# Rescheduling of the expert-retrieval work (one-hot building, gate scaling, retrieval, top-k pair selection) across the six-tile steps of the PEER loop

A Trainium2 kernel in raw Bass, reviewed for correctness before it was run.

## The reference

~~~python
import math
import jax, jax.numpy as jnp
from jax import lax
import numpy as np
D_MODEL = 1024
BATCH = 1
SEQ = 512
DEPTH = 1
NSA_HEADS = 8
NSA_KV_HEADS = 2
HEAD_DIM = 64
NSA_WIDTH = NSA_HEADS * HEAD_DIM
KV_WIDTH = NSA_KV_HEADS * HEAD_DIM
POOL_WIDTH = D_MODEL - NSA_WIDTH
POOL_GROUPS = 4
POOL_GROUP_DIM = POOL_WIDTH // POOL_GROUPS
POOL_WINDOWS = (2, 4, 8, 16)
N_GATES = 3 * NSA_HEADS
IN_WIDTH = NSA_WIDTH + 6 * KV_WIDTH + N_GATES + POOL_WIDTH
CMP_BLOCK = 32
CMP_STRIDE = 16
CMP_HIDDEN = 256
SLC_BLOCK = 64
SLC_COUNT = 16
WINDOW = 512
Q_BLOCK = 128
NEG = -1e30
FORCE = 1e6
N_BUCKETS = 32
MAX_DISTANCE = 128
PEER_HEADS = 8
PEER_KEYS = 128
PEER_EXPERTS = PEER_KEYS * PEER_KEYS
PEER_QDIM = 256
PEER_TOPK = 16
TOKEN_CHUNK = 128
ALPHA = (2 * DEPTH) ** 0.25
BETA = (8 * DEPTH) ** -0.25
LN_EPS = 1e-5
kernel_name = "nsa_pool_peer_hybrid_deepnorm"
def layer_norm(x, g, b):
    xf = x.astype(jnp.float32)
    mu = jnp.mean(xf, axis=-1, keepdims=True)
    var = jnp.mean(jnp.square(xf - mu), axis=-1, keepdims=True)
    return ((xf - mu) * lax.rsqrt(var + LN_EPS)).astype(x.dtype) * g + b
def rel_bucket(dist):
    dist = jnp.maximum(dist, 0)
    max_exact = N_BUCKETS // 2
    large = max_exact + (jnp.log(jnp.maximum(dist, 1).astype(jnp.float32) / max_exact)
                         / math.log(MAX_DISTANCE / max_exact)
                         * (N_BUCKETS - max_exact)).astype(jnp.int32)
    large = jnp.minimum(large, N_BUCKETS - 1)
    return jnp.where(dist < max_exact, dist, large)
def compress(k_raw, pe, w1, w2):
    B, T, G, dh = k_raw.shape
    n_cmp = (T - CMP_BLOCK) // CMP_STRIDE + 1
    idx = jnp.arange(n_cmp)[:, None] * CMP_STRIDE + jnp.arange(CMP_BLOCK)[None, :]
    blocks = k_raw[:, idx] + pe[None, None, :, None, :]
    flat = blocks.transpose(0, 3, 1, 2, 4).reshape(B, G, n_cmp, CMP_BLOCK * dh)
    return jax.nn.gelu(flat @ w1, approximate=False) @ w2
def nsa_attention(q, k_cmp, v_cmp, k_slc, v_slc, k_win, v_win, rel_table):
    B, G, R, T, dh = q.shape
    n_cmp = k_cmp.shape[2]
    n_slc = T // SLC_BLOCK
    k_sel = min(SLC_COUNT, n_slc)
    scale = dh ** -0.5
    cmp_start = jnp.arange(n_cmp) * CMP_STRIDE
    cmp_end = cmp_start + CMP_BLOCK - 1
    slc_start = jnp.arange(n_slc) * SLC_BLOCK
    overlap = ((cmp_start[:, None] <= slc_start[None, :] + SLC_BLOCK - 1)
               & (cmp_end[:, None] >= slc_start[None, :])).astype(jnp.float32)
    pad_k = jnp.pad(k_win, ((0, 0), (0, 0), (WINDOW, 0), (0, 0)))
    pad_v = jnp.pad(v_win, ((0, 0), (0, 0), (WINDOW, 0), (0, 0)))
    tab_g = rel_table.reshape(N_BUCKETS, G, R).transpose(1, 0, 2)
    g_idx = jnp.arange(G)[None, :, None, None]
    b_idx = jnp.arange(B)[:, None, None, None]
    j_idx = jnp.arange(n_slc)
    n_win = Q_BLOCK + WINDOW
    def head_bias(bucket):
        bias = rel_table[bucket]
        return bias.reshape(bucket.shape + (G, R)).transpose(2, 3, 0, 1).astype(jnp.float32)
    def block(qb):
        q0 = qb * Q_BLOCK
        qblk = lax.dynamic_slice_in_dim(q, q0, Q_BLOCK, axis=3)
        t = q0 + jnp.arange(Q_BLOCK)
        s = jnp.einsum('bgrqd,bgnd->bgrqn', qblk, k_cmp).astype(jnp.float32) * scale
        s = s + head_bias(rel_bucket(t[:, None] - cmp_end[None, :]))
        valid = cmp_end[None, :] <= t[:, None]
        p_cmp = jax.nn.softmax(jnp.where(valid, s, NEG), axis=-1) * valid
        o_cmp = jnp.einsum('bgrqn,bgnd->bgrqd', p_cmp.astype(v_cmp.dtype), v_cmp)
        imp = jnp.einsum('bgrqn,nj->bgqj', p_cmp, overlap)
        cur = t // SLC_BLOCK
        forced = (j_idx[None, :] == 0) | (j_idx[None, :] == cur[:, None]) | (j_idx[None, :] == cur[:, None] - 1)
        imp = jnp.where(forced, FORCE, imp)
        imp = jnp.where(slc_start[None, :] <= t[:, None], imp, NEG)
        _, sel = lax.top_k(imp, k_sel)
        pos = (sel[..., None] * SLC_BLOCK + jnp.arange(SLC_BLOCK)).reshape(B, G, Q_BLOCK, k_sel * SLC_BLOCK)
        ks = k_slc[b_idx, g_idx, pos]
        vs = v_slc[b_idx, g_idx, pos]
        s = jnp.einsum('bgrqd,bgqkd->bgrqk', qblk, ks).astype(jnp.float32) * scale
        bias = tab_g[g_idx, rel_bucket(t[None, None, :, None] - pos)]
        s = s + jnp.moveaxis(bias, -1, 2).astype(jnp.float32)
        valid = (pos <= t[None, None, :, None])[:, :, None]
        p_slc = jax.nn.softmax(jnp.where(valid, s, NEG), axis=-1)
        o_slc = jnp.einsum('bgrqk,bgqkd->bgrqd', p_slc.astype(vs.dtype), vs)
        kw = lax.dynamic_slice_in_dim(pad_k, q0, n_win, axis=2)
        vw = lax.dynamic_slice_in_dim(pad_v, q0, n_win, axis=2)
        kpos = q0 - WINDOW + jnp.arange(n_win)
        dist = t[:, None] - kpos[None, :]
        s = jnp.einsum('bgrqd,bgkd->bgrqk', qblk, kw).astype(jnp.float32) * scale
        s = s + head_bias(rel_bucket(dist))
        valid = (dist >= 0) & (dist < WINDOW) & (kpos[None, :] >= 0)
        p_win = jax.nn.softmax(jnp.where(valid, s, NEG), axis=-1)
        o_win = jnp.einsum('bgrqk,bgkd->bgrqd', p_win.astype(vw.dtype), vw)
        return o_cmp, o_slc, o_win
    outs = lax.map(block, jnp.arange(T // Q_BLOCK))
    def to_bthd(o):
        return o.transpose(1, 0, 4, 2, 3, 5).reshape(B, T, G * R, dh)
    return to_bthd(outs[0]), to_bthd(outs[1]), to_bthd(outs[2])
def pool_mixer(z, w, scale):
    B, T, _ = z.shape
    zf = z.astype(jnp.float32).reshape(B, T, POOL_GROUPS, POOL_GROUP_DIM)
    c = jnp.pad(jnp.cumsum(zf, axis=1), ((0, 0), (1, 0), (0, 0), (0, 0)))
    t = jnp.arange(T)
    outs = []
    for gi, win in enumerate(POOL_WINDOWS):
        lo = jnp.maximum(t + 1 - win, 0)
        s = c[:, 1:, gi] - c[:, lo, gi]
        cnt = (t + 1 - lo).astype(jnp.float32)
        outs.append(s / cnt[None, :, None] - zf[:, :, gi])
    y = jnp.stack(outs, axis=2).astype(z.dtype)
    y = jnp.einsum('btgc,gcd->btgd', y, w).reshape(B, T, POOL_WIDTH)
    return y * scale
def peer(h, wq, subkeys, u, v):
    B, T, D = h.shape
    n = B * T
    xf = h.reshape(n, D)
    q = (xf @ wq).reshape(n, PEER_HEADS, 2, PEER_QDIM // 2)
    s1 = jnp.einsum('nhd,kd->nhk', q[:, :, 0], subkeys[0]).astype(jnp.float32)
    s2 = jnp.einsum('nhd,kd->nhk', q[:, :, 1], subkeys[1]).astype(jnp.float32)
    v1, i1 = lax.top_k(s1, PEER_TOPK)
    v2, i2 = lax.top_k(s2, PEER_TOPK)
    cand = (v1[..., :, None] + v2[..., None, :]).reshape(n, PEER_HEADS, PEER_TOPK * PEER_TOPK)
    cand_id = (i1[..., :, None] * PEER_KEYS + i2[..., None, :]).reshape(n, PEER_HEADS, PEER_TOPK * PEER_TOPK)
    sc, ci = lax.top_k(cand, PEER_TOPK)
    eid = jnp.take_along_axis(cand_id, ci, axis=-1)
    gate = jax.nn.softmax(sc, axis=-1)
    nc = n // TOKEN_CHUNK
    def chunk(args):
        xc, ec, gc = args
        act = jax.nn.gelu(jnp.einsum('cd,chkd->chk', xc, u[ec]).astype(jnp.float32), approximate=False)
        return jnp.einsum('chk,chkd->cd', (gc * act).astype(xc.dtype), v[ec])
    out = lax.map(chunk, (xf.reshape(nc, TOKEN_CHUNK, D),
                          eid.reshape(nc, TOKEN_CHUNK, PEER_HEADS, PEER_TOPK),
                          gate.reshape(nc, TOKEN_CHUNK, PEER_HEADS, PEER_TOPK)))
    return out.reshape(B, T, D)
def setup_inputs(seed: int = 0) -> dict:
    key = jax.random.key(seed)
    ks = jax.random.split(key, 24)
    nrm = jax.random.normal
    L, D = DEPTH, D_MODEL
    f = CMP_BLOCK * HEAD_DIM
    return {
        "x": nrm(ks[0], (BATCH, SEQ, D), jnp.float32),
        "w_in": nrm(ks[1], (L, D, IN_WIDTH), jnp.float32) * D ** -0.5,
        "rel_table": nrm(ks[2], (N_BUCKETS, NSA_HEADS), jnp.float32) * 0.5,
        "cmp_pe_k": nrm(ks[3], (L, CMP_BLOCK, HEAD_DIM), jnp.float32) * 0.1,
        "cmp_pe_v": nrm(ks[4], (L, CMP_BLOCK, HEAD_DIM), jnp.float32) * 0.1,
        "cmp_k_w1": nrm(ks[5], (L, f, CMP_HIDDEN), jnp.float32) * f ** -0.5,
        "cmp_k_w2": nrm(ks[6], (L, CMP_HIDDEN, HEAD_DIM), jnp.float32) * CMP_HIDDEN ** -0.5,
        "cmp_v_w1": nrm(ks[7], (L, f, CMP_HIDDEN), jnp.float32) * f ** -0.5,
        "cmp_v_w2": nrm(ks[8], (L, CMP_HIDDEN, HEAD_DIM), jnp.float32) * CMP_HIDDEN ** -0.5,
        "pool_w": nrm(ks[9], (L, POOL_GROUPS, POOL_GROUP_DIM, POOL_GROUP_DIM), jnp.float32) * POOL_GROUP_DIM ** -0.5,
        "pool_scale": 1.0 + 0.02 * nrm(ks[10], (L, POOL_WIDTH), jnp.float32),
        "w_out": nrm(ks[11], (L, D, D), jnp.float32) * (D ** -0.5) * BETA,
        "ln1_g": 1.0 + 0.02 * nrm(ks[12], (L, D), jnp.float32),
        "ln1_b": 0.02 * nrm(ks[13], (L, D), jnp.float32),
        "peer_wq": nrm(ks[14], (L, D, PEER_HEADS * PEER_QDIM), jnp.float32) * D ** -0.5,
        "peer_subkeys": nrm(ks[15], (L, 2, PEER_KEYS, PEER_QDIM // 2), jnp.float32) * (PEER_QDIM // 2) ** -0.5,
        "peer_u": nrm(ks[16], (L, PEER_EXPERTS, D), jnp.float32) * D ** -0.5,
        "peer_v": nrm(ks[17], (L, PEER_EXPERTS, D), jnp.float32) * BETA,
        "ln2_g": 1.0 + 0.02 * nrm(ks[18], (L, D), jnp.float32),
        "ln2_b": 0.02 * nrm(ks[19], (L, D), jnp.float32),
    }
def reference(x, w_in, rel_table, cmp_pe_k, cmp_pe_v, cmp_k_w1, cmp_k_w2, cmp_v_w1, cmp_v_w2,
              pool_w, pool_scale, w_out, ln1_g, ln1_b, peer_wq, peer_subkeys, peer_u, peer_v,
              ln2_g, ln2_b):
    B, T, _ = x.shape
    G, R = NSA_KV_HEADS, NSA_HEADS // NSA_KV_HEADS
    splits = np.cumsum([NSA_WIDTH] + [KV_WIDTH] * 6 + [N_GATES]).tolist()
    h = x
    for l in range(DEPTH):
        proj = h @ w_in[l]
        q, kc, vc, kslc, vslc, kwin, vwin, gates, z = jnp.split(proj, splits, axis=-1)
        q = q.reshape(B, T, G, R, HEAD_DIM).transpose(0, 2, 3, 1, 4)
        kv = lambda a: a.reshape(B, T, G, HEAD_DIM)
        k_cmp = compress(kv(kc), cmp_pe_k[l], cmp_k_w1[l], cmp_k_w2[l])
        v_cmp = compress(kv(vc), cmp_pe_v[l], cmp_v_w1[l], cmp_v_w2[l])
        heads = lambda a: kv(a).transpose(0, 2, 1, 3)
        o_cmp, o_slc, o_win = nsa_attention(q, k_cmp, v_cmp, heads(kslc), heads(vslc),
                                            heads(kwin), heads(vwin), rel_table)
        g = jax.nn.sigmoid(gates.astype(jnp.float32)).astype(x.dtype).reshape(B, T, 3, NSA_HEADS, 1)
        nsa_out = (g[:, :, 0] * o_cmp + g[:, :, 1] * o_slc + g[:, :, 2] * o_win).reshape(B, T, NSA_WIDTH)
        pool_out = pool_mixer(z, pool_w[l], pool_scale[l])
        mix = jnp.concatenate([nsa_out, pool_out], axis=-1) @ w_out[l]
        h = layer_norm(ALPHA * h + mix, ln1_g[l], ln1_b[l])
        ffn = peer(h, peer_wq[l], peer_subkeys[l], peer_u[l], peer_v[l])
        h = layer_norm(ALPHA * h + ffn, ln2_g[l], ln2_b[l])
    return h
_drawn_inputs = setup_inputs
def setup_inputs(seed=0):
    import zlib
    import numpy as np
    out = dict(_drawn_inputs(seed))
    spreads = {}
    factors = {'cmp_pe_k': 16.272, 'pool_scale': 2.671, 'ln2_g': 8.469, 'ln2_b': 8.28}
    for name, (base, spread) in spreads.items():
        noise = np.random.default_rng([zlib.crc32(name.encode()), seed]).standard_normal(out[name].shape)
        drawn = base * np.exp(spread * noise) if base else spread * noise
        out[name] = __import__('jax').numpy.asarray(drawn.astype(out[name].dtype))
    for name, factor in factors.items():
        out[name] = (out[name] * factor).astype(out[name].dtype)
    return out
~~~

## The kernel before

This version passed the check below.

Parts that the change does not touch are left out, as marked.

~~~python
from contextlib import ExitStack
import numpy as np
import concourse.bass as bass
from concourse import mybir
P = 128
T = 512
D = 1024
TT = T // P
KC = D // P
HEADS, GROUPS, DH = 8, 2, 64
PAIRS = HEADS // GROUPS
UNITS = GROUPS * TT
CMP_BLOCK, CMP_STRIDE, CMP_HIDDEN = 32, 16, 256
N_CMP = (T - CMP_BLOCK) // CMP_STRIDE + 1
N_BUCKETS, MAX_DISTANCE = 32, 128
NEG = -1e30
POOL_WINDOWS = (2, 4, 8, 16)
POOL_GROUPS = len(POOL_WINDOWS)
PAD = max(POOL_WINDOWS)
PEER_HEADS, SIDES, TOPK = 8, 2, 16
N_EXP = 128
ALPHA = 2 ** 0.25
LN_EPS = 1e-5
LOWEST, HIGHEST = -3.0e38, 3.0e38
ACT_SCALE = 16.0
W_SCALE = 128.0
GATE_SCALE = 256.0
UNSCALE = 1.0 / (ACT_SCALE * W_SCALE)
FREV = 640
RAW = 3
SPLIT = 3
STEP = 6
F32, F16, U32 = mybir.dt.float32, mybir.dt.float16, mybir.dt.uint32
ALU, ACTF = mybir.AluOpType, mybir.ActivationFunctionType
AX_X = mybir.AxisListType.X
PROJ = ["kc0", "kc1", "vc0", "vc1", "vslc", "vwin", "kslc", "kwin",
        "q0", "q1", "q2", "q3", "z0", "z1", "z2", "z3"]
N_PROJ = len(PROJ)
WOUT_CHUNKS = [4, 5, 6, 7, 0, 1, 2, 3]
FIRST_WOUT = N_PROJ
FIRST_WQ = FIRST_WOUT + KC
FIRST_U = FIRST_WQ + PEER_HEADS * SIDES
FIRST_V = FIRST_U + N_EXP
N_TILES = FIRST_V + N_EXP
Q_STRAIGHT = (PEER_HEADS * SIDES) % STEP
Q_LOOPS = (PEER_HEADS * SIDES) // STEP
V_LOOPS = (N_EXP - RAW) // STEP
AHEAD = SPLIT - 1
SEG_STEPS = 4
SEG = SEG_STEPS * STEP
SEG_TILES = SEG + 2
N_SEG = TT + 1
TOK_STEP = P // SEG_STEPS
GROUP = 4
STEP_GROUPS = TOK_STEP // GROUP
RING = 4
GROUPS_AT = [[0], [1], [2, 3], [4], [5], [6, 7]]
assert SEG * N_SEG + 2 * TT == N_EXP
SLC, WIN = range(2)
GATE_CMP = 0
def n_cmp(i):
    return (i + 1) * P // CMP_STRIDE - 1
def layer(nc, x, xT, stream, w_gates, rel, rel_neg, onehot, w1, w2k, w2v, pe_kv, pool_w, pool_scale,
          inv_cnt, row_ok, ln1_g, ln1_b, subkeys, ln2_g, ln2_b, eye, iota_h, iota16, out,
          frev_d, act_d, w_d, res_d):
    ctx, front, first, attn, peer, stage_a, stage_b = (ExitStack() for _ in range(7))
    def sb(name, shape, dt=F32, scope=ctx):
        return scope.enter_context(nc.sbuf_tensor(name, shape, dt))
    def sem(name):
        return ctx.enter_context(nc.semaphore(name))
    raw = sb("raw", [P, RAW, D])
    w_hi = sb("w_hi", [P, SPLIT, D], F16)
    w_lo = sb("w_lo", [P, SPLIT, D], F16)
    a_hi = sb("a_hi", [P, KC, T], F16)
    a_lo = sb("a_lo", [P, KC, T], F16)
    ident = sb("ident", [P, P])
    iota_t = sb("iota_t", [P, P], F16)
    iota16_t = sb("iota16_t", [P, TOPK])
    ln_stats = sb("ln_stats", [P, 2, 6])
    ln_mv = sb("ln_mv", [P, TT, 2])
    ln_rstd = sb("ln_rstd", [P, TT, 2])
    eps_t = sb("eps_t", [P, 1])
    xT_t = sb("xT_t", [P, KC, T], F32, first)
    w1_t = sb("w1_t", [P, 2, CMP_BLOCK // 2, CMP_HIDDEN], F32, first)
    rel_t = sb("rel_t", [N_BUCKETS + 1, HEADS], F32, first)
    onehot_t = sb("onehot_t", [N_BUCKETS + 1, FREV], F32, first)
    frev = sb("frev", [HEADS, FREV], F32, first)
    cmp_in = sb("cmp_in", [P, 2, GROUPS + 1, T // 2], F32, first)
    hid = sb("hid", [P, 2, 2, GROUPS, N_CMP], F32, first)
    hid_b = sb("hid_b", [P, 4], F32, first)
    w2k_t = sb("w2k_t", [P, 2, P], F32, first)
    w2v_t = sb("w2v_t", [P, 2, DH], F32, first)
    w_gates_t = sb("w_gates_t", [P, KC, 3 * HEADS], F32, first)
    first_end = nc.sbuf_base
    first.close()
    neg_x = sb("neg_x", [P, 2, 2, T], F32, attn)
    probs = sb("probs", [P, 2, 2, T], F32, attn)
    probsT = sb("probsT", [P, 2, 2, T], F32, attn)
    neg_max = sb("neg_max", [P, 2, 2], F32, attn)
    row_sum = sb("row_sum", [P, 2, 2], F32, attn)
    row_scale = sb("row_scale", [P, 2, 2, 2], F32, attn)
    neg_xc = sb("neg_xc", [P, TT, 32], F32, attn)
    probs_c = sb("probs_c", [P, TT, 32], F32, attn)
    probsT_c = sb("probsT_c", [N_CMP, GROUPS, T], F32, attn)
    neg_max_c = sb("neg_max_c", [P, TT], F32, attn)
    row_sum_c = sb("row_sum_c", [P, TT], F32, attn)
    row_scale_c = sb("row_scale_c", [P, 2, TT], F32, attn)
    attn_end = nc.sbuf_base
    attn.close()
    sb("front_gap", [P, (max(first_end, attn_end) - nc.sbuf_base + 3) // 4], F32, front)
    bias_all = sb("bias_all", [P, GROUPS, PAIRS, T], F32, front)
    bias_cur = sb("bias_cur", [P, GROUPS, T], F32, front)
    qT = sb("qT", [P, PAIRS, T], F32, front)
    q_cur = sb("q_cur", [P, T], F32, front)
    kT_slc = sb("kT_slc", [P, T], F32, front)
    kT_win = sb("kT_win", [P, T], F32, front)
    v_slc = sb("v_slc", [P, TT, P], F32, front)
    v_win = sb("v_win", [P, TT, P], F32, front)
    gates = sb("gates", [P, TT, 3, HEADS], F32, front)
    kT_cmp = sb("kT_cmp", [P, N_CMP], F32, front)
    v_cmp = sb("v_cmp", [N_CMP, GROUPS, DH], F32, front)
    zp = sb("zp", [P, POOL_GROUPS, PAD + T], F32, front)
    win = sb("win", [P, 2, PAD + T], F32, front)
    inv_t = sb("inv_t", [P, POOL_GROUPS, T], F32, front)
    pool_wt = sb("pool_wt", [P, POOL_GROUPS, P], F32, front)
    pool_sc = sb("pool_sc", [P, POOL_GROUPS], F32, front)
    pool_sc16 = sb("pool_sc16", [P, POOL_GROUPS], F32, front)
    row_ok_t = sb("row_ok_t", [P, 1], F32, front)
    c_hi = sb("c_hi", [P, KC, T], F16, front)
    c_lo = sb("c_lo", [P, KC, T], F16, front)
    lng = sb("lng", [P, D], F32, front)
    lnb = sb("lnb", [P, D], F32, front)
    res = sb("res", [P, TT, D], F32, front)
    front.close()
    w_buf = sb("w_buf", [P, N_EXP, 2, P], F32, peer)
    picks_v = sb("picks_v", [P, TT, PEER_HEADS, SIDES, TOPK], F32, stage_a)
    picks_i = sb("picks_i", [P, TT, PEER_HEADS, SIDES, TOPK], F32, stage_a)
    best_v = sb("best_v", [P, TOPK], F32, stage_a)
    best_i = sb("best_i", [P, TOPK], U32, stage_a)
    best_ab = sb("best_ab", [P, SIDES, TOPK], U32, stage_a)
    eq = sb("eq", [P, SIDES, TOPK, TOPK], F32, stage_a)
    cand, cand_r = eq[:, 0], eq[:, 1]
    score = sb("score", [P, PEER_HEADS, TOPK], F32, stage_a)
    gsum = sb("gsum", [P, 2, PEER_HEADS], F32, stage_a)
    pick3 = sb("pick3", [P, 3, PEER_HEADS, TOPK], F32, stage_a)
    pickT = sb("pickT", [P, 4, P], F32, stage_a)
    gate_h = sb("gate_h", [P, P], F16, stage_a)
    pick_cur = sb("pick_cur", [P, 2, TOK_STEP], F32, stage_a)
    gate_cur = sb("gate_cur", [P, TOK_STEP], F32, stage_a)
    oh2 = sb("oh2", [P, RING, GROUP, P], F16, stage_a)
    eq1 = sb("eq1", [P, RING, GROUP, P], F16, stage_a)
    oh1 = sb("oh1", [P, RING, 2, GROUP, P], F16, stage_a)
# ... lines 153 to 171 left out
    bank = [ctx.enter_context(nc.psum_tensor(f"bank{i}", [P, 512], F32)) for i in range(8)]
# ... lines 173 to 219 left out
    def _(sp):
# ... lines 221 to 273 left out
        def step(seg, st, m0=0):
            base = seg * SEG_TILES
            for k in range(STEP):
                next_tile(FIRST_U + base + k, st)
                if base + k > 0:
                    save_act(base + k - 1, st)
                elif m0:
                    save_act(base + k - 1, st)
                if seg in (2, 3) and k in (1, 2, 4, 5):
                    save_w(seg - 2, st, (1, 2, 4, 5).index(k))
        for seg in range(N_SEG):
# ... lines 285 to 293 left out
            if seg < N_SEG - 1:
                for m in (seg * SEG_TILES + SEG, seg * SEG_TILES + SEG + 1):
                    next_tile(FIRST_U + m)
                    save_act(m - 1)
        save_act(N_EXP - 1)
# ... lines 299 to 327 left out
    def _(act):
        def hi(b, i=0):
            act.wait_ge(raw_in[b % RAW], 16 * turn(b, i))
            if b >= SPLIT:
# ... lines 332 to 334 left out
        for c in range(4):
            act.wait_ge(x_in[c], 16)
            nc.scalar.activation(a_hi[:, 2 * c:2 * c + 2], xT_t[:, 2 * c:2 * c + 2], ACTF.Copy,
                                 scale=ACT_SCALE).then_inc(x_hi_done, 1)
            if c < AHEAD:
                hi(c)
        def copy_out(b):
            name, ps = PROJ[b], bank[b % 2]
# ... lines 343 to 360 left out
        for b in range(N_PROJ):
            hi(b + AHEAD)
            copy_out(b)
            if b == 8:
# ... lines 365 to 386 left out
                act.wait_ge(t_done, UNITS * j + u - 1)
            if i == 0:
                for c in range(TT):
                    nc.scalar.activation(probs_c[:, c, 0:n_cmp(c)], neg_xc[:, c, 0:n_cmp(c)], ACTF.Exp,
                                         scale=-1.0, bias=neg_max_c[:, c:c + 1],
                                         accum_out=row_sum_c[:, c:c + 1])
            n = (i + 1) * P
            for br in (SLC, WIN):
                done = nc.scalar.activation(probs[:, par, br, 0:n], neg_x[:, par, br, 0:n], ACTF.Exp,
                                            scale=-1.0, bias=neg_max[:, par, br:br + 1],
                                            accum_out=row_sum[:, par, br:br + 1])
            done.then_inc(e_done, 1)
        def copy_pT(u, j):
            i, par = u % TT, u % 2
            act.wait_ge(t_done, UNITS * j + u + 1)
            if u >= 2:
                act.wait_ge(pv_done, UNITS * j + u - 1)
            nc.scalar.copy(probsT[:, par, SLC, 0:(i + 1) * P], bank[5][:, 0:(i + 1) * P])
            nc.scalar.copy(probsT[:, par, WIN, 0:(i + 1) * P],
                           bank[6][:, 0:(i + 1) * P]).then_inc(pt_act, 1)
        with act.Fori(0, PAIRS) as j:
            for u in range(UNITS + 1):
                if u < UNITS:
                    exps(u, j)
                if u >= 1:
                    copy_pT(u - 1, j)
            act.wait_ge(pv_done, UNITS * j + UNITS)
            nc.scalar.activation(c_hi[:, j, :], bank[7][:], ACTF.Copy, scale=ACT_SCALE).then_inc(oT_hi, 1)
        for g in range(POOL_GROUPS):
            act.wait_ge(pool_ps, g + 1)
            nc.scalar.activation(c_hi[:, PAIRS + g, :], bank[g][:], ACTF.Copy,
                                 scale=pool_sc16[:, g:g + 1]).then_inc(pool_hi, 1)
        for b in range(FIRST_WOUT, FIRST_WQ):
            hi(b + AHEAD)
        def ln_sqrt(tt, n):
            act.wait_ge(ln_var, n + 1)
            nc.scalar.activation(ln_rstd[:, tt, 0:1], ln_mv[:, tt, 1:2], ACTF.Sqrt,
                                 bias=eps_t[:]).then_inc(ln_std, 1)
        for s in range(TT + 2):
            if s < TT:
                ln_sqrt(s, s)
            if s >= 2:
                tt = s - 2
                act.wait_ge(hT_ps, tt + 1)
                for half, ps in enumerate(banks_of(tt)):
                    done = nc.scalar.activation(
                        a_hi[:, 4 * half:4 * half + 4, tt * P:(tt + 1) * P],
                        ps[:].rearrange("p (c t) -> p c t", c=4), ACTF.Copy, scale=ACT_SCALE)
                done.then_inc(hT_hi, 1)
                nc.scalar.mul(res[:, tt], res[:, tt], ALPHA).then_inc(res_alpha, 1)
        def query(hs, i=0):
            b = FIRST_WQ + hs
            hi(b + AHEAD, i)
            act.wait_ge(tile_used, num(b, i) + 1)
            if hs >= 2:
                act.wait_ge(sim_ps, num(hs, i) - 1)
            nc.scalar.activation(q_s[:, hs % 2], bank[b % 2][:], ACTF.Copy,
                                 scale=UNSCALE).then_inc(q_done, 1)
            if hs >= 1:
                copy_sim(hs - 1, i)
        def copy_sim(hs, i=0):
            act.wait_ge(sim_ps, num(hs, i) + 1)
            if hs >= 2:
                act.wait_ge(top_done, num(hs, i) - 1)
            nc.scalar.copy(sim[:, hs % 2].rearrange("p t k -> p (t k)"),
                           bank[5 + hs % 2][:]).then_inc(sim_sb, 1)
        for hs in range(Q_STRAIGHT):
            query(hs)
        with act.Fori(0, Q_LOOPS) as i:
            for k in range(STEP):
                query(Q_STRAIGHT + k, i)
        copy_sim(PEER_HEADS * SIDES - 1)
        act.wait_ge(res_out, 16)
        def gelu(m, i=0, later=False):
            b = FIRST_U + m
            act.wait_ge(tile_used, num(b, i) + 1)
            if m >= RAW or later:
                act.wait_ge(act_saved[m % RAW], 16 * (turn(m, i) - 1))
            nc.scalar.activation(act_out[:, m % RAW], bank[b % 2][:], ACTF.Gelu,
                                 scale=UNSCALE).then_inc(act_done, 1)
        def copy_w(tt, st, q):
            n = tt * (P // GROUP) + STEP_GROUPS * st + q
            act.wait_ge(wbank_done, n + RING + 1)
            nc.scalar.activation(w_buf[:, :, tt % 2, bass.ds(TOK_STEP * st + GROUP * q, GROUP)],
                                 w_bank[q % RING][:].rearrange("p (t i) -> p i t", t=GROUP), ACTF.Copy,
                                 scale=1.0 / GATE_SCALE).then_inc(wbank_free, 1)
        def gate_high(tt, st, q):
            act.wait_ge(eq_done, tt * (P // GROUP) + STEP_GROUPS * st + q + 1)
            for t in range(GROUP):
                c = GROUP * q + t
                done = nc.scalar.activation(oh1[:, q % RING, 0, t], eq1[:, q % RING, t], ACTF.Copy,
                                            scale=gate_cur[:, c:c + 1])
            done.then_inc(oh_hi_done, 1)
        def step(seg, st, later=False):
            for k in range(STEP):
                if seg >= 1:
                    if k == 0:
                        act.wait_ge(pickT_done, seg)
                        nc.scalar.copy(gate_cur[:], pickT[:, 2, bass.ds(TOK_STEP * st, TOK_STEP)])
                        act.drain()
                    for q in GROUPS_AT[k]:
                        gate_high(seg - 1, st, q)
                hi(FIRST_U + seg * SEG_TILES + k + AHEAD, st)
                gelu(seg * SEG_TILES + k, st, later)
                if seg >= 1:
                    for q in GROUPS_AT[k]:
                        copy_w(seg - 1, st, q)
        act.sem_inc(wbank_free, RING)
        for seg in range(N_SEG):
            if seg == 0:
                step(0, 0)
                with act.Fori(1, SEG_STEPS) as st:
                    step(0, st, True)
            else:
                if seg >= 3:
                    act.wait_ge(w_saved[seg - 3], 16 * 16)
                with act.Fori(0, SEG_STEPS) as st:
                    step(seg, st)
            if seg < N_SEG - 1:
                hi(FIRST_U + seg * SEG_TILES + SEG + AHEAD)
                act.wait_ge(score_done, seg + 1)
                nc.scalar.activation(score[:], score[:], ACTF.Exp).then_inc(exp_done, 1)
                gelu(seg * SEG_TILES + SEG)
                hi(FIRST_U + seg * SEG_TILES + SEG + 1 + AHEAD)
                gelu(seg * SEG_TILES + SEG + 1)
        def g_high(m, i=0):
            act.wait_ge(g_done, num(m, i) + 1)
            if m >= 1:
                act.wait_ge(tile_used, num(FIRST_V + m, i) - 1)
            nc.scalar.activation(g_hi[:, m % 2], g_f[:, m % 2], ACTF.Copy,
                                 scale=ACT_SCALE).then_inc(g_hi_done, 1)
        g_high(0)
        def v_body(m, i=0):
            if m + AHEAD < N_EXP:
                hi(FIRST_V + m + AHEAD, i)
            g_high(m + 1, i)
        with act.Fori(0, V_LOOPS) as i:
            for k in range(STEP):
                v_body(k, i)
        for m in range(V_LOOPS * STEP, N_EXP - 1):
            v_body(m)
        for tt in range(TT):
            ln_sqrt(tt, TT + tt)
    @block.vector
    def _(dve):
        def lo(b, i=0):
            dve.wait_ge(hi_done, num(b, i) + 1)
            nc.vector.scalar_tensor_tensor(
                out=w_lo[:, b % SPLIT], in0=raw[:, b % RAW], scalar=W_SCALE, in1=w_hi[:, b % SPLIT],
                op0=ALU.mult, op1=ALU.subtract).then_inc(lo_done, 1)
        def low_of(dst, src, high, scale=ACT_SCALE):
            return nc.vector.scalar_tensor_tensor(out=dst, in0=src, scalar=scale, in1=high,
                                                  op0=ALU.mult, op1=ALU.subtract)
        nc.vector.memset(eps_t[:], LN_EPS)
        for c in range(4):
            dve.wait_ge(x_hi_done, c + 1)
            low_of(a_lo[:, 2 * c:2 * c + 2], xT_t[:, 2 * c:2 * c + 2],
                   a_hi[:, 2 * c:2 * c + 2]).then_inc(x_lo_done, 1)
            if c < AHEAD:
                lo(c)
            if c == 0:
                dve.wait_ge(frev_ps, 1)
                nc.vector.tensor_copy(frev[:, 0:FREV // 2], bank[5][0:HEADS, 0:FREV // 2])
                nc.vector.tensor_copy(frev[:, FREV // 2:], bank[6][0:HEADS, 0:FREV // 2]).then_inc(frev_sb, 1)
        for b in range(N_PROJ):
            lo(b + AHEAD)
            if b == 7:
                dve.wait_ge(consts_in, 16 * 8)
                nc.vector.tensor_scalar(pool_sc16[:], pool_sc[:], ACT_SCALE, None, ALU.mult)
                dve.wait_ge(hid_ps, 1)
                ps = bank[2][:, 0:12 * N_CMP].rearrange("p (a g n) -> p a g n", a=4, g=3)
                nc.vector.tensor_copy(hid_b[:], ps[:, :, GROUPS, 0]).then_inc(hid_b_done, 1)
            if b == 9:
                gv = gates[:].rearrange("p t b h -> p (t b h)")
                dve.wait_ge(gates_exp, 1)
                nc.vector.tensor_scalar(gv, gv, 1.0, None, ALU.add)
                dve.drain()
                nc.vector.reciprocal(gv, gv)
                dve.drain()
                nc.vector.tensor_scalar(gates[:, 0, GATE_CMP], gates[:, 0, GATE_CMP], row_ok_t[:], None, ALU.mult)
                dve.drain()
        def bias_max(u, j):
            g, i, par = u // TT, u % TT, u % 2
            if i == 0:
                dve.wait_ge(bias_ready, GROUPS * j + g + 1)
            dve.wait_ge(s_done, UNITS * j + u + 1)
            if u >= 2:
                dve.wait_ge(e_done, UNITS * j + u - 1)
            dve.nop(nofuse=True)
            first_c = T - (i + 1) * P
            if i == 0:
                for c in range(TT):
                    c0 = T - (c + 1) * P + CMP_BLOCK - 1
                    nc.vector.tensor_tensor_reduce(
                        out=neg_xc[:, c, 0:n_cmp(c)], in0=bank[4][:, 32 * c:32 * c + n_cmp(c)],
                        in1=bias_cur[:, g, c0:c0 + CMP_STRIDE * (n_cmp(c) - 1) + 1:CMP_STRIDE],
                        scale=-1.0, scalar=HIGHEST, op0=ALU.add, op1=ALU.min,
                        accum_out=neg_max_c[:, c:c + 1])
# ... lines 585 to 636 left out
        for b in range(FIRST_WOUT, FIRST_WQ):
            lo(b + AHEAD)
        def ln_moments(r, tt, n, unscale):
            dve.wait_ge(mix_done, n + 1)
# ... lines 641 to 656 left out
        for s in range(TT + 2):
            if s < TT:
                ln_moments(res, s, s, UNSCALE)
            if 1 <= s <= TT:
                ln_normal(res, s - 1, s - 1)
            if s >= 2:
                tt = s - 2
                dve.wait_ge(hT_hi, tt + 1)
                for half, ps in enumerate(banks_of(tt)):
                    at = (slice(None), slice(4 * half, 4 * half + 4), slice(tt * P, (tt + 1) * P))
                    done = low_of(a_lo[at], ps[:].rearrange("p (c t) -> p c t", c=4), a_hi[at])
                done.then_inc(hT_lo, 1)
        def top_keys(hs, i=0):
            s = sim[:, hs % 2]
            dve.wait_ge(sim_sb, num(hs, i) + 1)
            dve.nop(nofuse=True)
            for tt in range(TT):
                nc.vector.max(top_v[:, tt, 0:8], s[:, tt])
            dve.drain()
            for tt in range(TT):
                nc.vector.match_replace(sim_r[:, tt], in_to_replace=top_v[:, tt, 0:8], in_values=s[:, tt],
                                        imm_value=LOWEST)
            dve.drain()
            for tt in range(TT):
                nc.vector.max(top_v[:, tt, 8:16], sim_r[:, tt])
                nc.vector.max_index(top_i[:, tt, 0:8], top_v[:, tt, 0:8], s[:, tt])
            dve.drain()
            for tt in range(TT):
                nc.vector.max_index(top_i[:, tt, 8:16], top_v[:, tt, 8:16], sim_r[:, tt])
            dve.drain()
            head = hs // SIDES + (STEP // SIDES) * i
            for dst, src in ((picks_v, top_v), (picks_i, top_i)):
                done = nc.vector.tensor_copy(
                    dst[:, :, bass.ds(head, 1), hs % SIDES, :].rearrange("p t o k -> p t (o k)"), src)
            done.then_inc(top_done, 1)
            dve.drain()
        def query(hs, i=0):
            lo(FIRST_WQ + hs + AHEAD, i)
            if hs >= 1:
                top_keys(hs - 1, i)
        for hs in range(Q_STRAIGHT):
            query(hs)
        with dve.Fori(0, Q_LOOPS) as i:
            for k in range(STEP):
                query(Q_STRAIGHT + k, i)
        top_keys(PEER_HEADS * SIDES - 1)
        def best_pairs(tt, st, sub):
            h = bass.ds(2 * st + sub, 1)
            a = picks_v[:, tt, h, 0, :].rearrange("p o k -> p (o k)").unsqueeze(2).to_broadcast([P, TOPK, TOPK])
            b = picks_v[:, tt, h, 1, :].to_broadcast([P, TOPK, TOPK])
            nc.vector.tensor_tensor(cand, a, b, ALU.add)
            dve.drain()
            c, r = (t.rearrange("p a b -> p (a b)") for t in (cand, cand_r))
            nc.vector.max(best_v[:, 0:8], c)
            dve.drain()
            nc.vector.match_replace(r, in_to_replace=best_v[:, 0:8], in_values=c, imm_value=LOWEST)
            dve.drain()
            nc.vector.max(best_v[:, 8:16], r)
            nc.vector.max_index(best_i[:, 0:8], best_v[:, 0:8], c)
            dve.drain()
            nc.vector.max_index(best_i[:, 8:16], best_v[:, 8:16], r)
            nc.vector.tensor_scalar(score[:, h, :].rearrange("p o k -> p (o k)"), best_v[:], best_v[:, 0:1],
                                    None, ALU.subtract)
            dve.drain()
        def expert_ids(tt, st, sub):
            h = bass.ds(2 * st + sub, 1)
            nc.vector.tensor_scalar(best_ab[:, 0], best_i[:], 4, None, ALU.logical_shift_right)
            nc.vector.tensor_scalar(best_ab[:, 1], best_i[:], 15, None, ALU.bitwise_and)
            dve.drain()
            sides = [P, SIDES * TOPK, TOPK]
            nc.vector.tensor_tensor(eq[:].rearrange("p s k a -> p (s k) a"),
                                    best_ab[:].rearrange("p s k -> p (s k)").unsqueeze(2).to_broadcast(sides),
                                    iota16_t[:].unsqueeze(1).to_broadcast(sides), ALU.is_equal)
            dve.drain()
            ids = picks_i[:, tt, h].rearrange("p o s k -> p (o s) k").unsqueeze(2)
            nc.vector.tensor_tensor(eq[:], eq[:], ids.to_broadcast([P, SIDES, TOPK, TOPK]), ALU.mult)
            dve.drain()
            nc.vector.tensor_reduce(pick3[:, 0:2, h, :].rearrange("p s o k -> p s (o k)"), eq[:],
                                    AX_X, ALU.add)
            dve.drain()
        def one_hots(tt, st, q):
            dve.wait_ge(wbank_done, tt * (P // GROUP) + STEP_GROUPS * st + q + 1)
            for t in range(GROUP):
                c = GROUP * q + t
                nc.vector.tensor_scalar(eq1[:, q % RING, t], iota_t[:], pick_cur[:, 0, c:c + 1], None,
                                        ALU.is_equal)
                done = nc.vector.tensor_scalar(oh2[:, q % RING, t], iota_t[:], pick_cur[:, 1, c:c + 1], None,
                                               ALU.is_equal)
            done.then_inc(eq_done, 1)
        def step(seg, st):
            for k in range(STEP):
                if seg >= 1:
                    if k == 0:
                        nc.vector.tensor_copy(pick_cur[:], pickT[:, 0:2, bass.ds(TOK_STEP * st, TOK_STEP)])
                        dve.drain()
                    for q in GROUPS_AT[k]:
                        one_hots(seg - 1, st, q)
                lo(FIRST_U + seg * SEG_TILES + k + AHEAD, st)
                if seg < TT and k in (0, 3):
                    best_pairs(seg, st, k // 3)
                if seg < TT and k in (1, 4):
                    expert_ids(seg, st, k // 3)
        dve.wait_ge(res_out, 16)
        for seg in range(N_SEG):
            with dve.Fori(0, SEG_STEPS) as st:
                step(seg, st)
            if seg < N_SEG - 1:
                dve.drain().then_inc(score_done, 1)
                lo(FIRST_U + seg * SEG_TILES + SEG + AHEAD)
                dve.wait_ge(exp_done, seg + 1)
                nc.vector.tensor_reduce(gsum[:, 0], score[:], AX_X, ALU.add)
                dve.drain()
                nc.vector.reciprocal(gsum[:, 1], gsum[:, 0])
                dve.drain()
                nc.vector.scalar_tensor_tensor(
                    out=pick3[:, 2], in0=score[:], scalar=GATE_SCALE,
                    in1=gsum[:, 1].unsqueeze(2).to_broadcast([P, PEER_HEADS, TOPK]),
                    op0=ALU.mult, op1=ALU.mult).then_inc(pick_done, 1)
                lo(FIRST_U + seg * SEG_TILES + SEG + 1 + AHEAD)
                dve.wait_ge(pickT_ps, seg + 1)
                nc.vector.tensor_copy(pickT[:, 0:3].rearrange("p r t -> p (r t)"), bank[4][:, 0:3 * P])
                dve.drain()
                nc.vector.tensor_copy(gate_h[:], pickT[:, 2])
                dve.drain()
                nc.vector.tensor_tensor(pickT[:, 3], pickT[:, 2], gate_h[:], ALU.subtract)
                dve.drain().then_inc(pickT_done, 1)
        def g_product(m, i=0):
            s = m % RAW
            dve.wait_ge(act_back[s], 32 * turn(m, i))
            nc.vector.tensor_tensor(g_f[:, m % 2, 0:2 * P], act_in[:, s, 0:2 * P], w_in_t[:, s], ALU.mult)
            nc.vector.tensor_tensor(
                g_f[:, m % 2, 2 * P:].rearrange("p (b t) -> p b t", b=2),
                act_in[:, s, 2 * P:].rearrange("p (b t) -> p b t", b=2),
                w_buf[:, bass.ds(num(m, i), 1)].rearrange("p o b t -> p (o b) t"), ALU.mult).then_inc(g_done, 1)
        def g_low(m, i=0):
            dve.wait_ge(g_hi_done, num(m, i) + 1)
            low_of(g_lo[:, m % 2], g_f[:, m % 2], g_hi[:, m % 2]).then_inc(g_lo_done, 1)
        def v_body(m, i=0):
            g_product(m + 1, i)
            if m + AHEAD < N_EXP:
                lo(FIRST_V + m + AHEAD, i)
            g_low(m + 1, i)
        g_product(0)
        g_low(0)
        with dve.Fori(0, V_LOOPS) as i:
            for k in range(STEP):
                v_body(k, i)
        for m in range(V_LOOPS * STEP, N_EXP - 1):
            v_body(m)
        dve.wait_ge(res_back, 16)
        for tt in range(TT + 1):
            if tt < TT:
                ln_moments(res2, tt, TT + tt, UNSCALE)
            if tt >= 1:
                ln_normal(res2, tt - 1, TT + tt - 1)
    @block.gpsimd
    def _(pool):
        nc.gpsimd.memset(cmp_in[:, :, GROUPS, :], 0.0)
        pool.drain().then_inc(zeroed, 1)
        nc.gpsimd.memset(zp[:, :, 0:PAD], 0.0)
        nc.gpsimd.memset(win[:, :, 0:PAD], 0.0)
        pool.drain()
        def copy_cur(g, j):
            rows = slice(g * DH, (g + 1) * DH)
            nc.gpsimd.tensor_copy(q_cur[rows, :], qT[rows, bass.ds(j, 1), :].rearrange("p o t -> p (o t)")
                                  if not isinstance(j, int) else qT[rows, j, :])
            pool.drain().then_inc(q_ready, 1)
        def copy_bias(g, j):
            nc.gpsimd.tensor_copy(bias_cur[:, g, :], bias_all[:, g, bass.ds(j, 1), :].rearrange("p o t -> p (o t)")
                                  if not isinstance(j, int) else bias_all[:, g, j, :])
            pool.drain().then_inc(bias_ready, 1)
        pool.wait_ge(bias_in, 16)
        for g in range(GROUPS):
            copy_bias(g, 0)
        pool.wait_ge(evac, PROJ.index("q3") + 1)
        for g in range(GROUPS):
            copy_cur(g, 0)
        pool.wait_ge(consts_in, 16 * 8)
        pool.wait_ge(evac, N_PROJ)
        pool.drain()
        for g, window in enumerate(POOL_WINDOWS):
            src, shift, w = zp[:, g], 1, 0
            while shift < window:
                nc.gpsimd.tensor_tensor(win[:, w, PAD:], src[:, PAD:], src[:, PAD - shift:PAD + T - shift], ALU.add)
                pool.drain()
                src, w, shift = win[:, w], 1 - w, 2 * shift
            nc.gpsimd.tensor_tensor(win[:, w, PAD:], src[:, PAD:], inv_t[:, g], ALU.mult)
            pool.drain()
            nc.gpsimd.tensor_tensor(zp[:, g, PAD:], win[:, w, PAD:], zp[:, g, PAD:], ALU.subtract).then_inc(y_done, 1)
            pool.drain()
        with pool.Fori(0, PAIRS - 1) as j:
            for g in range(GROUPS):
                pool.wait_ge(s_done, UNITS * j + TT * (g + 1))
                copy_cur(g, j + 1)
                pool.wait_ge(x_done, UNITS * j + TT * (g + 1))
                copy_bias(g, j + 1)
        pool.wait_ge(res_in, 16 * 3)
# ... lines 854 to 880 left out
    def _(pe):
# ... lines 882 to 886 left out
        def wT_times_aT(b, i=0, x_waits=False):
            s, ps = b % SPLIT, bank[b % 2][:]
            pe.wait_ge(lo_done, num(b, i) + 1)
            for c in range(KC):
                if x_waits and c % 2 == 0:
                    pe.wait_ge(x_lo_done, c // 2 + 1)
                cols = slice(c * P, (c + 1) * P)
# ... lines 894 to 905 left out
        def rows_times_tile(b, i, l_hi, l_lo, start, stop, done_sem=None):
            s = b % SPLIT
            pe.wait_ge(lo_done, num(b, i) + 1)
            for tt in range(TT):
                toks = slice(tt * P, (tt + 1) * P)
                for lhs, rhs in ((l_hi, w_hi), (l_hi, w_lo), (l_lo, w_hi)):
                    for half in range(2):
                        done = mm(banks_of(tt)[half][:], lhs[:, toks], rhs[:, s, half * T:(half + 1) * T],
                                  start=start and rhs is w_hi and lhs is l_hi, stop=stop and lhs is l_lo)
                if done_sem is not None and tt < TT - 1:
                    done.then_inc(done_sem, 1)
            if done_sem is not None:
# ... lines 918 to 992 left out
        def outputs(u, j):
# ... lines 994 to 1002 left out
            for v, br in ((v_slc, SLC), (v_win, WIN)):
                for c in range(i + 1):
                    done = mm(ps, v[:, c, cols], probsT[:, par, br, c * P:(c + 1) * P], start=False,
                              stop=br == WIN and c == i)
            done.then_inc(pv_done, 1)
        with pe.Fori(0, PAIRS) as j:
# ... lines 1009 to 1055 left out
        def experts(m, i=0, later=False):
            if m >= 2 or later:
                pe.wait_ge(act_done, num(m, i) - 1)
            else:
                pe.wait_ge(q_done, PEER_HEADS * SIDES - 1 + m)
            wT_times_aT(FIRST_U + m, i)
        def retrieval(tt, st, q):
            n = tt * (P // GROUP) + STEP_GROUPS * st + q
# ... lines 1064 to 1071 left out
        def step(seg, st, later=False):
            for k in range(STEP):
                experts(seg * SEG_TILES + k, st, later)
                if seg >= 1:
                    for q in GROUPS_AT[k]:
                        retrieval(seg - 1, st, q)
        for seg in range(N_SEG):
# ... lines 1079 to 1085 left out
            if seg < N_SEG - 1:
                experts(seg * SEG_TILES + SEG)
                pe.wait_ge(pick_done, seg + 1)
                for row in range(3):
                    done = nc.tensor.transpose(bank[4][:, row * P:(row + 1) * P],
                                               pick3[:, row].rearrange("p h k -> p (h k)"), ident[:])
                done.then_inc(pickT_ps, 1)
                experts(seg * SEG_TILES + SEG + 1)
        pe.wait_ge(act_done, N_EXP)
        def v_tile(m, i=0, start=False, stop=False):
# ... lines 1096 to 1112 left out
def kernel(x, w_in, rel_table, cmp_pe_k, cmp_pe_v, cmp_k_w1, cmp_k_w2, cmp_v_w1, cmp_v_w2, pool_w,
# ... lines 1114 to 1145 left out
    stream[FIRST_WOUT:FIRST_WQ] = w_out[rows].reshape(KC, P, D)
    stream[FIRST_WQ:FIRST_U] = column_tiles(wq)
    stream[FIRST_U:FIRST_V] = u.reshape(N_EXP, P, KC, P).transpose(0, 3, 2, 1).reshape(N_EXP, P, D)
    stream[FIRST_V:] = v.reshape(N_EXP, P, D)
    dist = T - 1 - np.arange(FREV)
# ... lines 1151 to 1188 left out
    for name, a in arrays.items():
        a = np.ascontiguousarray(a)
        inputs[f"in_{name}"] = a
        args.append(nc.dram_tensor(f"in_{name}", a.shape, mybir.dt.from_np(a.dtype), kind="ExternalInput").ap())
    args.append(nc.dram_tensor("out", (T, D), F32, kind="ExternalOutput").ap())
    for name, shape in (("bias_rows", (HEADS, P, FREV)), ("gelu_act", (N_EXP, P, T)),
                        ("retrieval", (P, N_EXP, 2 * P)), ("residual", (T, D))):
        args.append(nc.dram_tensor(name, shape, F32, kind="Internal").ap())
# ... lines 1197 to 1200 left out
~~~

## The change

The change gives the vector engine its own schedule, `ROWS_AT`, so that one-hot rows are built up to one tile before the scalar and tensor engines consume them under `GROUPS_AT`. The scalar engine now splits the next weight tile (`hi`) before it scales gates, so the vector engine's `lo` no longer waits behind `gate_high`. The `best_pairs` and `expert_ids` calls move to tiles 1, 3 and 5, where the vector engine has fewer one-hot rows to build. The arithmetic is meant to stay the same.

~~~diff
--- before.py
+++ after.py
@@ -53,9 +53,10 @@
 TOK_STEP = P // SEG_STEPS
 GROUP = 4
 STEP_GROUPS = TOK_STEP // GROUP
 RING = 4
-GROUPS_AT = [[0], [1], [2, 3], [4], [5], [6, 7]]
+ROWS_AT = [[0, 1], [2], [3, 4], [5], [6, 7], []]
+GROUPS_AT = [[0], [1], [2], [3, 4], [5], [6, 7]]
 assert SEG * N_SEG + 2 * TT == N_EXP
 SLC, WIN = range(2)
 GATE_CMP = 0
 def n_cmp(i):
@@ -478,16 +479,16 @@
                                             scale=gate_cur[:, c:c + 1])
             done.then_inc(oh_hi_done, 1)
         def step(seg, st, later=False):
             for k in range(STEP):
+                hi(FIRST_U + seg * SEG_TILES + k + AHEAD, st)
                 if seg >= 1:
                     if k == 0:
                         act.wait_ge(pickT_done, seg)
                         nc.scalar.copy(gate_cur[:], pickT[:, 2, bass.ds(TOK_STEP * st, TOK_STEP)])
                         act.drain()
                     for q in GROUPS_AT[k]:
                         gate_high(seg - 1, st, q)
-                hi(FIRST_U + seg * SEG_TILES + k + AHEAD, st)
                 gelu(seg * SEG_TILES + k, st, later)
                 if seg >= 1:
                     for q in GROUPS_AT[k]:
                         copy_w(seg - 1, st, q)
@@ -748,15 +749,19 @@
                 if seg >= 1:
                     if k == 0:
                         nc.vector.tensor_copy(pick_cur[:], pickT[:, 0:2, bass.ds(TOK_STEP * st, TOK_STEP)])
                         dve.drain()
-                    for q in GROUPS_AT[k]:
+                    for q in ROWS_AT[k]:
                         one_hots(seg - 1, st, q)
                 lo(FIRST_U + seg * SEG_TILES + k + AHEAD, st)
-                if seg < TT and k in (0, 3):
-                    best_pairs(seg, st, k // 3)
-                if seg < TT and k in (1, 4):
-                    expert_ids(seg, st, k // 3)
+                if seg < TT:
+                    if k == 1:
+                        best_pairs(seg, st, 0)
+                    if k == 3:
+                        expert_ids(seg, st, 0)
+                    if k == 5:
+                        best_pairs(seg, st, 1)
+                        expert_ids(seg, st, 1)
         dve.wait_ge(res_out, 16)
         for seg in range(N_SEG):
             with dve.Fori(0, SEG_STEPS) as st:
                 step(seg, st)
~~~

## The check

The check is the build for the chip, then a run in the instruction-level simulator with its race detector on. The run must end, and the outputs must be finite and agree with the reference within bounds. The ways it can end:

A. it passes
B. a data race: two accesses to the same memory (SBUF, PSUM or DRAM) that nothing orders, a PSUM bank conflict among them
C. a semaphore race: a wait that different increments can meet, or an increment or clear that is not ordered with a wait and can change what the wait sees
D. deadlock or hang: instructions wait on each other for ever, whether the build finds the cycle, the simulator stops, or the run times out
E. NaN or inf turns up in an output or on the way
F. wrong values: finite, but they differ from the reference by more than the check allows
G. a read of memory that was never written or still holds another tile's data, or an access out of bounds
H. the build refuses the kernel: no space, an operand or instruction that the hardware rules do not allow, or a check of the builder such as low-precision accumulation
I. the chip stops the program with an error

## The review, before the run

The main risk is a cycle among DVE, ACT and PE, because the consumer schedule moved later while the producer schedule moved earlier over a ring of four.

**Group coverage.** `ROWS_AT` lists 0,1 | 2 | 3,4 | 5 | 6,7 | none. `GROUPS_AT` lists 0 | 1 | 2 | 3,4 | 5 | 6,7. Each holds all eight groups once, in rising order, so `eq_done`, `oh_hi_done`, `wbank_done` and `wbank_free` still gain 8 per step and 32 per segment. The waits use `tt * (P // GROUP) + STEP_GROUPS * st + q`, which does not depend on k. Every group is produced at a k no later than its consuming k.

**Deadlock, worked through.** `one_hots` for group n waits `wbank_done >= n + 1`. `copy_w` waits for `n + RING + 1`, so the semaphore has a head start of RING, and the `one_hots` wait means retrieval n-4 is done.
- At k=0, rows 0 and 1 need the previous step's groups 4 and 5 (PE k=3 and k=4).
- At k=1, row 2 needs the previous group 6. At k=2, row 3 needs the previous group 7, and row 4 needs this step's group 0 (PE k=0).
- At k=3, row 5 needs group 1 (PE k=1).
- At k=4, rows 6 and 7 need groups 2 and 3 (PE k=2 and k=3). This is the tightest point and deserves the least trust.

At that last point DVE has finished `lo` through tile 5, and PE k=3 needs only `lo` of tile 3. Retrieval 3 needs `eq_done` of group 3, set by DVE at k=2, and `gate_high(3)` on ACT at k=3. Before that, ACT runs `hi` of tile 5, `gelu(2)` and `copy_w(2)`. None of these needs `lo` of tile 6 or rows 6 and 7. No cycle.

`gate_high(4)` at ACT k=3 needs row 4, made at DVE k=2. PE retrieval 7 needs `copy_w(3)`, which is at ACT k=3. Both come earlier.

**`hi` moved ahead of `gate_high`.** Tile k+2 reuses the split slot of tile k-1. `gelu(k-1)`, earlier on ACT, already waited `tile_used` for that tile. The raw slot was freed by `lo` of tile k-1, at DVE k-3. The move removes a wait from DVE's path and adds none.

**Ring reuse.** `eq1` and `oh2` are rewritten only after retrieval n-4, and that retrieval consumes `oh1`, which is made from `eq1`. ACT writes `oh1` after `eq_done`, so it inherits the same order. Running DVE earlier does not bypass the wait.

**Per-step scalars.** `pick_cur` is written and read by DVE, with `dve.drain()` after the copy. `gate_cur` is written and read by ACT, with `act.drain()`. The next write of each still follows its last read on the same in-order engine. `pickT` is rewritten after `pickT_ps`, behind every retrieval of the segment and behind ACT's `exp_done`.

**Selection buffers.** `cand` and `cand_r` alias `eq`, and `best_i` has one copy. The order is still pairs(0), ids(0), pairs(1), ids(1). Nothing between k=1 and k=3 writes `best_i`. The back-to-back calls at k=5 are separated by the drain that ends `best_pairs`. The Trainium skill's VectorE page warns that a same-engine read-after-write is not safe by program order alone, and every such pair keeps its drain. Heads `2 * st + sub` still cover 0 to 7 before `score_done`.

**End of the phase.** On ACT, `copy_w` for groups 6 and 7 still follows the last `gelu`, as before. DVE's `lo` no longer implies that the last `gate_high` finished. `g_product(0)` waits `act_back`, though, and the sync engine has `save_act(N_EXP - 1)` ahead of its last left-out section, where the reloads most likely sit. The final `gelu` follows `gate_high` on ACT, so reuse of stage memory keeps that order. PE's use of all banks follows `g_lo`, which follows `g_high(0)`, after the last `copy_w`.

**Build and numerics.** Shapes, dtypes, operands and arithmetic are unchanged. The left-out GpSimd lines most likely follow `eq_done` in the same group order. They are the remaining unknown.

Chances: A 90%, B 4%, C 1%, D 3%, E 0.3%, F 0.8%, G 0.4%, H 0.4%, I 0.1%.

Forecast: A.

## The result

The version failed with a data race.

~~~text
RaceCondition: Single-core race (core 0)
WRITE(pick_cur) without proper synchronization with prior op READ(pick_cur) which is DVE instruction #2173, but this WRITE is only synchronized with DVE instructions through #2171.
Prior Instruction I-4435 : DVE TensorScalarPtr wait:S[wbank_done]>=R[DVE_tmp_4432] out=[dt.float16@eq1_set+1024:[[2048, 128], [1, 128]]] in=[dt.float16@iota_t_set:[[128, 128], [1, 128]], dt.float32@pick_cur_set+24:[[64, 128], [1, 1]]] op0=AluOpType.is_equal reverse0=False op1=AluOpType.bypass reverse1=False apply_transpose=False is_tensor_scalar_addr=False is_scalar_tensor_tensor=False is_tensor_tensor_scan=False negate_second_output=False 
Current Instruction I-4338 : DVE TensorCopy out=[dt.float32@pick_cur_set:[[64, 128], [1, 64]]] in=[dt.float32@pickT_set:R[DVE_tmp_4343][[512, 128], [128, 2], [1, 32]]] 
~~~

## The repair

A later version passed the same check. Against the failing version:

~~~diff
--- before.py
+++ after.py
@@ -742,18 +742,19 @@
                 nc.vector.tensor_scalar(eq1[:, q % RING, t], iota_t[:], pick_cur[:, 0, c:c + 1], None,
                                         ALU.is_equal)
                 done = nc.vector.tensor_scalar(oh2[:, q % RING, t], iota_t[:], pick_cur[:, 1, c:c + 1], None,
                                                ALU.is_equal)
             done.then_inc(eq_done, 1)
         def step(seg, st):
             for k in range(STEP):
                 if seg >= 1:
                     if k == 0:
+                        dve.drain()
                         nc.vector.tensor_copy(pick_cur[:], pickT[:, 0:2, bass.ds(TOK_STEP * st, TOK_STEP)])
                         dve.drain()
                     for q in ROWS_AT[k]:
                         one_hots(seg - 1, st, q)
                 lo(FIRST_U + seg * SEG_TILES + k + AHEAD, st)
                 if seg < TT:
                     if k == 1:
                         best_pairs(seg, st, 0)
                     if k == 3:
~~~

## Why

**Which instructions.** The current instruction is `nc.vector.tensor_copy(pick_cur[:], pickT[:, 0:2, bass.ds(TOK_STEP * st, TOK_STEP)])`. The prior one is a `tensor_scalar` that reads `pick_cur_set+24` and writes `eq1_set+1024`. Counted in elements, 24 is `c = GROUP * q + t` with q = 6 and t = 0. The offset 1024 is `eq1[:, 6 % RING, 0]`, which is slot 2 times 4 times 128. So the unproven read is the first one of group 6. The write is the refill of `pick_cur` on a later trip of the same loop.

**Which loop.** In segments 1 to 3, `best_pairs` and `expert_ids` run at k = 5, after rows 6 and 7, and their drains cover those reads. With `seg == TT` (segment 4), `if seg < TT` removes them. From the drain just after one refill to the next refill there is then no drain. The first refill there follows readers of segment 3, which those drains cover, so the gap opens from the second trip on. The message does not say which later trip tripped first.

**What ordered the pair before.** It was a path through ACT that no line names. On DVE, `lo` at k = 5 waits `hi_done`. In the earlier version ACT ran `gate_high` for groups 6 and 7 at k = 5 and only then `hi`. `gate_high` waits `eq_done`, which the last one-hot of each group increments. So passing that `lo` proved that every read of `pick_cur` had completed, and the refill came after it.

**What the change did.** It moved `hi(FIRST_U + seg * SEG_TILES + k + AHEAD, st)` above the `gate_high` loop. At k = 5, `hi` now follows `gate_high` only through k = 4, which is group 5. The k = 5 `lo` therefore proves DVE only through the last one-hot of group 5.

DVE order from there is: last one-hot of group 5, `lo` at k = 3, first one-hot of group 6. Those match #2171, an unproven #2172, and #2173, which is exactly the gap in the message. The `wbank_done` waits of groups 6 and 7 do not help. They prove retrievals 2 and 3, not the current rows.

`ROWS_AT` is not the cause by itself. With `hi` still after `gate_high`, the k = 5 `lo` would cover rows 6 and 7 wherever they were built earlier in the step. With `hi` moved and the old row schedule kept, the gap would remain. Neither mixture was run.

**The repair.** The added `dve.drain()` before the copy makes DVE finish all earlier instructions, including the 16 one-hots of groups 6 and 7, before `pick_cur` is overwritten. That is a real order, not a way to quiet the checker. It is the only line changed, and the version then passed, so nothing else in the change needed repair for this check. In segments 1 to 3 the new drain adds no order, because `expert_ids` at k = 5 already ends in one.

**Not settled.** The evidence does not show the cost of the added drain, or whether any wrong value ever reached `pick_cur` readers. The waits left out inside `hi` are not visible, but the #2171 limit shows that they do not close the gap.

## On a chip

Harm on a chip looks unlikely but was not run: by the code, two full `lo` instructions stand between the last reader of `pick_cur` and the refill. The Trainium skill's VectorE page measures stale data only for read-after-write between adjacent instructions, and reports that one intervening instruction removed it. It measures nothing for a write after a read by an earlier instruction, so safety here is an inference.

## The review in hindsight

The review went wrong at "The next write of each still follows its last read on the same in-order engine." It took issue order as completion order for `pick_cur`, although the code drains between dependent DVE instructions in `top_keys`, `best_pairs` and `expert_ids`. It then checked "every such pair keeps its drain" for reads after writes only, and never for the refill after the reads.

Two of its other steps held the missing half. "The move removes a wait from DVE's path and adds none" counts the lost wait as a gain without asking what it had ordered. "DVE's `lo` no longer implies that the last `gate_high` finished" states the lost proof outright, but applies it only to the memory reused after the phase.

The printed code was enough to find the missing order, apart from the waits left out inside `hi`. Following the refill backwards in segment 4 meets `lo` at k = 5, then `lo` at k = 4, then rows 7 and 6, with no drain. The `hi_done` wait now reaches only `gate_high` of group 5. The analysis that no deadlock arises agrees with the later passing run.

## What to carry to other kernels

When a change moves an increment earlier on one engine, list everything the matching wait used to prove, including the order of the waiting engine's own earlier instructions that came back through a third semaphore. Check single-copy buffers refilled on each loop trip for a write after a read between two compute instructions of one engine such as VectorE, since this race detector does not accept program order there. Do it separately for the last segment or trip, where skipped work takes its drains away.
